# A change to a kernel

A Trainium2 kernel in Tile for eight cores. Each change is traced through the code before it is run; then its result is given, and at the end why.

## The inputs

From the reference program:

~~~python
D_MODEL = 1024
BATCH = 1
SEQ = 256
DEPTH = 1
GRID_W = 64
CTX_LEN = 256
N_HEADS = 8
N_KV_HEADS = 2
Q_PER_KV = N_HEADS // N_KV_HEADS
HEAD_DIM = 64
ATTN_WIDTH = N_HEADS * HEAD_DIM
KV_WIDTH = N_KV_HEADS * HEAD_DIM
WINDOW = 128
ATTN_BLOCK = 128
SGU_HEADS = 8
SGU_HEAD_DIM = 64
SGU_WIDTH = SGU_HEADS * SGU_HEAD_DIM
SGU_CHUNK = 128
MIX_WIDTH = ATTN_WIDTH + SGU_WIDTH
KV_START = ATTN_WIDTH
KV_END = ATTN_WIDTH + 2 * KV_WIDTH
IN_WIDTH = KV_END + 2 * SGU_WIDTH
N_EXPERTS = 32
TOP_K = 4
D_FF_EXPERT = 1024
SWIGLU_LIMIT = 7.0
SWIGLU_ALPHA = 1.702
MOE_BLOCK = 256
ROPE_THETA = 10000.0
EPS = 1e-6
N_MOD = 6
kernel_name = "hybrid_swa_sgu_moe_dit_block"
_drawn_inputs = setup_float32
def setup_float32(seed: int = 0) -> dict:
    key = jax.random.key(0)
    ks = jax.random.split(key, 27)
    f32 = jnp.float32
    def nrm(k, shape, scale):
        return jax.random.normal(k, shape, f32) * scale
    def gain(k, shape):
        return 1.0 + 0.02 * jax.random.normal(k, shape, f32)
    L = DEPTH
    return {
        "x": nrm(ks[0], (BATCH, SEQ, D_MODEL), 1.0),
        "c": nrm(ks[1], (BATCH, D_MODEL), 1.0),
        "ctx": nrm(ks[2], (BATCH, CTX_LEN, D_MODEL), 1.0),
        "c_ctx": nrm(ks[3], (D_MODEL,), 1.0),
        "w_ada": nrm(ks[4], (L, D_MODEL, N_MOD * D_MODEL), 0.5 * D_MODEL ** -0.5),
        "b_ada": nrm(ks[5], (L, N_MOD * D_MODEL), 0.02),
        "g_pre_mix": gain(ks[6], (L, D_MODEL)),
        "g_post_mix": gain(ks[7], (L, D_MODEL)),
        "g_pre_ffn": gain(ks[8], (L, D_MODEL)),
        "g_post_ffn": gain(ks[9], (L, D_MODEL)),
        "w_in": nrm(ks[10], (L, D_MODEL, IN_WIDTH), D_MODEL ** -0.5),
        "b_in": nrm(ks[11], (L, IN_WIDTH), 0.02),
        "attn_sink": nrm(ks[12], (L, N_HEADS), 0.5),
        "sgu_ln_g": gain(ks[13], (L, SGU_WIDTH)),
        "sgu_ln_b": nrm(ks[14], (L, SGU_WIDTH), 0.02),
        "sgu_w": nrm(ks[15], (L, SGU_HEADS, SGU_CHUNK, SGU_CHUNK), SGU_CHUNK ** -0.5),
        "sgu_b": gain(ks[16], (L, SGU_HEADS, SGU_CHUNK)),
        "g_attn_out": gain(ks[17], (L, ATTN_WIDTH)),
        "g_sgu_out": gain(ks[18], (L, SGU_WIDTH)),
        "w_out": nrm(ks[19], (L, MIX_WIDTH, D_MODEL), MIX_WIDTH ** -0.5),
        "b_out": nrm(ks[20], (L, D_MODEL), 0.02),
        "w_router": nrm(ks[21], (L, D_MODEL, N_EXPERTS), D_MODEL ** -0.5),
        "b_router": nrm(ks[22], (L, N_EXPERTS), 0.01),
        "w_gate_up": nrm(ks[23], (L, N_EXPERTS, D_MODEL, 2 * D_FF_EXPERT), D_MODEL ** -0.5),
        "b_gate_up": nrm(ks[24], (L, N_EXPERTS, 2 * D_FF_EXPERT), 0.02),
        "w_down": nrm(ks[25], (L, N_EXPERTS, D_FF_EXPERT, D_MODEL), D_FF_EXPERT ** -0.5),
        "b_down": nrm(ks[26], (L, N_EXPERTS, D_MODEL), 0.02),
    }
def setup_float32(seed=0):
    import zlib
    import numpy as np
    out = dict(_drawn_inputs(seed))
    spreads = {}
    factors = {'g_pre_mix': 3.45,
     'g_post_mix': 3.133,
     'g_post_ffn': 8.0,
     'attn_sink': 8.0,
     'sgu_ln_g': 5.034,
     'sgu_ln_b': 4.182,
     'sgu_b': 8.0,
     'g_attn_out': 6.46,
     'g_sgu_out': 4.519,
     'b_out': 4.286,
     'b_router': 3.298,
     'b_gate_up': 8.0,
     'b_down': 8.0}
    for name, (base, spread) in spreads.items():
        noise = np.random.default_rng([zlib.crc32(name.encode()), seed]).standard_normal(out[name].shape)
        drawn = base * np.exp(spread * noise) if base else spread * noise
        out[name] = jnp.asarray(drawn.astype(out[name].dtype))
    for name, factor in factors.items():
        out[name] = (out[name] * factor).astype(out[name].dtype)
    return out
def setup_inputs():
    return {k: jnp.asarray(v).astype(jnp.bfloat16) for k, v in setup_float32(0).items()}
~~~

## The kernel

This version passes the check below. Parts that the changes do not touch are left out, as marked.

~~~python
import numpy as np
import ml_dtypes
from contextlib import ExitStack
import concourse.bass as bass
import concourse.tile as tile
from concourse import mybir
BF = mybir.dt.bfloat16
F32 = mybir.dt.float32
F32R = mybir.dt.float32r
ACT = mybir.ActivationFunctionType
ALU = mybir.AluOpType
AX = mybir.AxisListType
ET = mybir.EngineType
PSUM = bass.MemoryType.PSUM
GROUPS = [list(range(8))]
ALL8 = ("core_a", "core_b", "hbm")
EPS = 1e-6
C = 128
CS = 96
NW = 14
NPRE = 29
def input_shard_spec():
    return {
        "sgu_w": (None, ALL8, None, None),
        "sgu_b": (None, ALL8, None),
        "sgu_ln_g": (None, ALL8),
        "sgu_ln_b": (None, ALL8),
        "attn_sink": (None, ALL8),
        "w_gate_up": (None, ALL8, None, None),
        "b_gate_up": (None, ALL8, None),
        "w_down": (None, ALL8, None, None),
        "b_down": (None, ALL8, None),
    }
def f32_consts():
    n = np.arange(256)
    inv = (10000.0 ** (-np.arange(16, dtype=np.float32) / 16)).astype(np.float32)
    ar = (n // 64).astype(np.float32)[:, None] * inv
    ac = (n % 64).astype(np.float32)[:, None] * inv
    cos = np.concatenate([np.cos(ar), np.cos(ar), np.cos(ac), np.cos(ac)], 1)
    sin = np.concatenate([-np.sin(ar), np.sin(ar), -np.sin(ac), np.sin(ac)], 1)
    tab = np.stack([cos, sin], 0).astype(np.float32)
    keys = np.zeros((4, 128, 2, 64), np.float32)
    keys[:, 0:64, 0] = 1
    keys[:, 64:128] = tab.reshape(2, 4, 64, 64).transpose(1, 2, 0, 3)
    return tab.reshape(2, 2, 128, 64).transpose(2, 0, 1, 3).reshape(128, 256).copy(), keys.reshape(4, 128, 128)
def row_consts():
    r = np.zeros((32, 8 * 128 + 256 + 5), np.float32)
    for a in range(4):
        for half in range(2):
            for j in range(4):
                c = 128 * (2 * a + half) + 32 * j
                r[8 * a + 2 * j + half, c:c + 32] = 1
    r[0:4, 1024:1088] = [[1], [0], [1], [0]]
    r[0:4, 1088:1152] = [[0], [1], [0], [1]]
    r[0:4, 1152:1280] = [[0], [1], [0], [1]]
    r[16:24, 1280] = 1
    r[:, 1281:1285] = np.arange(32)[:, None] % 4 == np.arange(4)[None, :]
    return r[:, 0:1024].astype(ml_dtypes.bfloat16), r[:, 1024:].copy()
def bf_consts():
    p = np.arange(128)
    m0 = np.where(p[None, :] > p[:, None], -1e30, 0.0)
    m1 = np.where(p[None, :] < p[:, None], -1e30, 0.0)
    lstrict = (p[:, None] < p[None, :]).astype(np.float32)
    iota = np.broadcast_to(p[None, :], (128, 128))
    sel32 = (p[:, None] % 32 == p[None, :] % 32).astype(np.float32)
    bsel = np.zeros((128, 128))
    for j in range(4):
        bsel[j, 32 * j:32 * j + 32] = 1
    return np.concatenate([m0, m1, lstrict, iota, sel32, bsel], 1).astype(ml_dtypes.bfloat16)
def kernel(tc, ins, outs):
    nc = tc.nc
    out = outs[0]
    V, S, G, T = nc.vector, nc.scalar, nc.gpsimd, nc.tensor
    pid = nc.partition_id()
    fcq, fck = f32_consts()
    fc_d = nc.inline_tensor(fcq, name="f32_consts")
    fk_d = nc.inline_tensor(fck, name="key_consts")
    rsb, rsf = row_consts()
    rs_d = nc.inline_tensor(rsb, name="row_sel")
    rc_d = nc.inline_tensor(rsf, name="row_consts")
    bc_d = nc.inline_tensor(bf_consts(), name="bf_consts")
    with ExitStack() as es:
        cp = es.enter_context(tc.tile_pool(name="cp", bufs=1))
        wp = es.enter_context(tc.tile_pool(name="wp", bufs=1))
        es.enter_context(tc.manual_schedule(engines={ET.PE, ET.DVE, ET.Activation, ET.SP}))
        def wunit(name, dt=BF):
            return wp.tile([128, 4096 if dt is BF else 2048], dt, tag="w", bufs=NW, name=name)
        def W(shape, dt, name):
            return cp.tile(shape, dt, name=name)
        warm = W([128, 1], F32, "warm")
        V.memset(warm[:], 0.0)
        crow = W([16, 128], BF, "crow")
        nc.scalar.dma_start(crow[0:8, :], ins["c_ctx"][:].rearrange("(k p) -> k p", p=128))
        nc.scalar.dma_start(crow[8:16, :], ins["c"][0, :].rearrange("(k p) -> k p", p=128))
        S.activation(warm[:], warm[:], ACT.Tanh)
        wa_src = ins["w_ada"][0].rearrange("(k p) n -> p k n", p=128)
        wadaA = wunit("wadaA")[:, 0:2048].rearrange("p (k n) -> p k n", k=8)
        winst = []
        def wload(dst, src, depth=4, after=None):
            i = nc.sync.dma_start(dst, src)
            deps = [winst[-depth]] if len(winst) >= depth else []
            for d in deps + ([after] if after is not None else []):
                tc.add_manual_dep(i.ins, d.ins.name,
                                  mybir.DependencyInfo(mybir.DependencyClass.Sync, mybir.DependencyReason.DATA),
                                  reason="bound the loads in flight")
            winst.append(i)
        for m in range(2):
            wload(wadaA[:, 4 * m:4 * m + 4, :], wa_src[:, 4 * m:4 * m + 4, bass.ds(pid * 256, 256)], depth=3)
        kvh = pid // 4
        quarter = pid % 4
        xin = wunit("xin")[:].rearrange("p (t d) -> p t d", t=4)
        nc.sync.dma_start(xin[0:64, 2, :], ins["ctx"][0, bass.ds(quarter * 64, 64), :])
        nc.sync.dma_start(xin[64:128, 2, :], ins["x"][0, bass.ds(quarter * 64, 64), :])
        badar = W([1, 768], BF, "badar")
        nc.scalar.dma_start(badar[:, 0:256], ins["b_ada"][:, bass.ds(pid * 256, 256)])
        nc.scalar.dma_start(badar[:, 256:768], ins["b_ada"][:, bass.ds(2048 + pid * 512, 512)])
        vrow = W([1, 161], BF, "vrow")
        brow = W([1, 320], BF, "brow")
        bfull = W([1, 1792], BF, "bfull")
        nc.scalar.dma_start(bfull[:], ins["b_in"][:])
        rc = W([32, 261], F32, "rc")
        msel = W([32, 8, 128], BF, "msel")
        wsg = W([128, 128], BF, "wsg")
        rowsB = W([81, 128], BF, "rowsB")
        nc.scalar.dma_start(rowsB[0:8, :], ins["g_pre_mix"][0].rearrange("(q p) -> q p", p=128))
        win = wunit("win")[:, 0:2560].rearrange("p (k n) -> p k n", k=8)
        w_in = ins["w_in"][0].rearrange("(k p) n -> p k n", p=128)
        offs = [512 + kvh * 64, 640 + kvh * 64, pid * 64, 768 + pid * 64, 1280 + pid * 64]
        def load_win(i):
            wload(win[:, :, 64 * i:64 * i + 64], w_in[:, :, bass.ds(offs[i], 64)], depth=5)
        wload(xin[:, 0:2, :], ins["x"][0].rearrange("(t p) d -> p t d", p=128), depth=3)
        for dst, src in ((wsg[:], ins["sgu_w"][0, 0]), (rowsB[8:16, 0:64], ins["g_attn_out"][0].rearrange("(h c) -> h c", c=64)),
                         (rowsB[8:16, 64:128], ins["g_sgu_out"][0].rearrange("(h c) -> h c", c=64)), (rowsB[80:81, :], ins["sgu_b"][0]),
                         (rowsB[16:80, :], ins["b_gate_up"][0].rearrange("e (c p) -> (e c) p", p=128))):
            nc.sync.dma_start(dst, src)
        for i in range(5):
            load_win(i)
            if i == 1:
                nc.sync.dma_start(rc[:], rc_d[:])
        rope = W([128, 2, 2, 64], F32, "rope")
        ropek = W([128, 2, 64], F32, "ropek")
        nc.sync.dma_start(ropek[:], fk_d[bass.ds(quarter, 1), :, :].rearrange("o p (a n) -> p (o a) n", a=2))
        nc.sync.dma_start(rope[:], fc_d[:].rearrange("p (a t n) -> p a t n", a=2, t=2))
        bcst = W([128, 768], BF, "bcst")
        nc.sync.dma_start(bcst[:], bc_d[:])
        wadaB = wunit("wadaB")[:].rearrange("p (k n) -> p k n", k=8)
        nc.sync.dma_start(msel[:], rs_d[:].rearrange("p (a n) -> p a n", a=8))
        for m in range(4):
            wload(wadaB[:, 2 * m:2 * m + 2, :], wa_src[:, 2 * m:2 * m + 2, bass.ds(2048 + pid * 512, 512)], depth=5)
        mask = [bcst[:, 0:128], bcst[:, 128:256]]
        lstrict, iota, sel32b, bsel = (bcst[:, 128 * i:128 * i + 128] for i in (2, 3, 4, 5))
        identb = W([128, 128], BF, "identb")
        G.memset(identb[:], 1.0)
        G.affine_select(identb[:], identb[:], pattern=[[-1, 128]], compare_op=ALU.is_equal, fill=0.0, base=0, channel_multiplier=1)
        onesb = W([128, 512], BF, "onesb")
        V.memset(onesb[:], 1.0)
        hi4 = W([1, 4], BF, "hi4")
        V.memset(hi4[:], 0.0)
        V.memset(hi4[:, 0:2], 1.0)
        mh = W([128, 4], F32, "mh")
        V.memset(mh[:], -0.5)
        grow = W([32, 128], BF, "grow")
        V.memset(grow[:], 1.0)
        def gl_(dst, src):
            nc.gpsimd.dma_start(dst, src)
# ... lines 166 to 172 left out
        gall_ = W([128, 2, 32], BF, "gall_")
        kall_ = W([128, 2, 32], BF, "kall_")
        colB = W([128, 81], F32, "colB")
        sel32 = W([128, 128], F32, "sel32")
# ... lines 177 to 195 left out
        pp = pes.enter_context(tc.tile_pool(name="pp", bufs=1))
        def P_(shape, dt, name):
            return pp.tile(shape, dt, name=name)
# ... lines 199 to 213 left out
        with tc.tile_pool(name="psA", bufs=1, space=PSUM) as ps:
            def small(name, dt=F32, n=512):
                return ps.tile([128, n], dt, tag="s", bufs=1, name=name)
            pdum = ps.tile([128, 512], F32, name="pdum")
            def keep_warm(n):
                for _ in range(n):
                    T.matmul(pdum[:], onesb[:, 0:128], onesb[:], start=True, stop=True)
            keep_warm(5)
            V.tensor_copy(identf[:], identb[:])
# ... lines 223 to 236 left out
            with tc.collective(replica_groups=GROUPS, shared_outs=[mA_[:]], sems=1) as cc:
                (recv,) = cc.sems
                T.matmul(pmA[0:4, 0:256], hi4[:], badar[:, 0:256], start=True, stop=False)
                for k in range(8):
                    T.matmul(pmA[0:4, 0:256], cl[:, k, :], wadaA[:, k, :], start=False, stop=k == 7)
                V.tensor_copy(msA[:], pmA[0:4, 0:256])
                cc.remote_dma_broadcast_einops(mA_[:], msA[:], remote_sem=recv, repeat="R m (a f) -> S (R a) m f", sizes={"a": 2})
                cc.wait_inc(recv, 16, acquire=[mA_[:]])
            pq = [ps.tile([128, 512], F32, name=f"pq{t}") for t in range(2)]
# ... lines 246 to 251 left out
            def xtrans(ts, name):
                pt = ps.tile([128, 2048], BF, tag="x", bufs=2, name=name)
                for i, t in enumerate(ts):
                    for k in range(8):
                        o = 1024 * i + 128 * k
                        T.transpose(pt[:, o:o + 128], xin[:, t, 128 * k:128 * k + 128], identb[:])
                return pt[:].rearrange("p (t k n) -> p t k n", t=2, k=8)
            def xsq(t):
                S.activation(sq[:], xin[:, t, :], ACT.Square, accum_out=ss[:, t:t + 1])
# ... lines 261 to 272 left out
            def small_load(dst, src):
                i = nc.gpsimd.dma_start(dst, src)
                tc.add_manual_dep(i.ins, mSi.ins.name,
                                  mybir.DependencyInfo(mybir.DependencyClass.Sync, mybir.DependencyReason.DATA),
                                  reason="behind the first exchange")
# ... lines 278 to 285 left out
            S.copy(wsT[:], pw[:, 0:128])
            T.matmul(pq[1][:, 256:417], onesb[0:1, 0:128], vrow[:], start=True, stop=True)
            V.tensor_scalar(rst[:, 0:3], ss[:, 0:3], 1.0 / 1024, EPS, op0=ALU.mult, op1=ALU.add)
            G.tensor_tensor(rstd[:, 0:3], rst[:, 0:3], mh[:, 0:3], op=ALU.pow)
# ... lines 290 to 303 left out
            def w_hi(k):
                S.mul(wx[:, 0, k, :], win[:, k, 128:320], aS[:, 1, k:k + 1])
            def w_lo(k):
                V.scalar_tensor_tensor(wx[:, 1, k, :], win[:, k, 128:320], aS[:, 1, k:k + 1], wx[:, 0, k, :], op0=ALU.mult, op1=ALU.subtract)
            def tk_mul(q):
                V.tensor_tensor(tk[:, 4 * q:4 * q + 4, :].rearrange("p k (m n) -> p k m n", m=2),
                                ptk[:, 0, 4 * q:4 * q + 4, :].rearrange("p k (m n) -> p k m n", m=2),
                                aS[:, :, 4 * q:4 * q + 4].rearrange("p m k -> p k m").unsqueeze(3).to_broadcast([128, 4, 2, 64]), op=ALU.mult)
            def tk_hi(q):
                S.copy(hk[:, 0, 4 * q:4 * q + 4, :], tk[:, 4 * q:4 * q + 4, :])
            def tk_lo(q):
                V.tensor_sub(hk[:, 1, 4 * q:4 * q + 4, :], tk[:, 4 * q:4 * q + 4, :], hk[:, 0, 4 * q:4 * q + 4, :])
            def shift(o, n, sel):
                pc4 = small("pc4")
                for kk in range(8):
                    T.matmul(pc4[0:4, 0:n], sh4[:, kk, :], win[:, kk, o:o + n], start=kk == 0, stop=kk == 7)
                S.copy(c4[:, o:o + n], pc4[0:4, 0:n])
            def shift_b(o, n, sel):
                pcb = small("pcb")
                T.matmul(pcb[:, 0:n], sel, c4[:, o:o + n], start=True, stop=False)
                T.matmul(pcb[:, 0:n], onesb[0:1, 0:128], brow[:, o:o + n], start=False, stop=True)
                S.copy(cbx[:, o:o + n], pcb[:, 0:n])
            tk_mul(0)
# ... lines 327 to 336 left out
            pkv = ps.tile([128, 1024], F32, tag="x", bufs=2, name="pkv")
            for k in range(4):
                T.matmul(pkv[:, 0:128], hk[:, 0, k, :], win[:, k, 0:128], start=k == 0, stop=False)
            shift_b(0, 128, cselk)
            tk_lo(0)
            for k in range(4, 8):
                T.matmul(pkv[:, 0:128], hk[:, 0, k, :], win[:, k, 0:128], start=False, stop=False)
            w_hi(2)
            shift_b(128, 192, cselx)
# ... lines 346 to 348 left out
            for k in range(8):
                T.matmul(pkv[:, 0:128], hk[:, 1, k, :], win[:, k, 0:128], start=False, stop=k == 7)
            w_lo(0)
            w_lo(1)
            w_lo(2)
            def proj(k):
                for t in range(2):
                    for v in range(2):
                        T.matmul(pq[t][:, 0:192], xTb[:, k, 128 * t:128 * t + 128], wx[:, v, k, :],
                                 start=k == 0 and v == 0, stop=k == 7 and v == 1)
# ... lines 359 to 379 left out
            for t in range(2):
                S.mul(uvp[:, t, :], pq[t][:, 64:192], rstd[:, t:t + 1])
        def expert_units(e, us=None, ds_=None):
            old, us, ds_, pc_ = (us, ds_), us or [], ds_ or [], []
            for i, c0 in enumerate((0, 1024, 512, 1536)):
# ... lines 385 to 410 left out
        with tc.tile_pool(name="ps", bufs=1, space=PSUM) as ps:
            def bank(name, dt=F32, n=512):
                return ps.tile([128, n], dt, tag="b", bufs=7, name=name)
            pdum = ps.tile([128, 512], F32, name="pdumb")
            COS, SIN = rope[:, 0], rope[:, 1]
# ... lines 416 to 432 left out
            def mod_mm(ks):
                for k in ks:
                    if k == 0:
                        T.matmul(pmB[0:4, :], hi4[:], badar[:, 256:768], start=True, stop=False)
                    T.matmul(pmB[0:4, :], cl[:, k, :], wadaB[:, k, :], start=False, stop=k == 7)
            pqT = bank("pqT")
            pkT = bank("pkT")
# ... lines 440 to 466 left out
            with tc.collective(replica_groups=GROUPS, shared_outs=[sall[:], mB_[:], orecv[:]], sems=3) as cc:
# ... lines 468 to 474 left out
                PT = [P_([128, 2, 512], BF, f"PT{n}") for n in range(2)]
                den = P_([128, 4], F32, "den")
                def scores(n):
                    T.matmul(pss[n][:], qT[:, 128 * n:128 * n + 128], kT[:], start=True, stop=False)
                    b = 2 - 2 * n
                    T.matmul(pss[n][:].rearrange("p (r z s) -> p r z s", r=4, z=2)[:, b:b + 2, 1, :], identb[:],
                             mask[n].rearrange("p (r s) -> p r s", r=2), start=False, stop=True)
                def smax(n):
                    V.tensor_reduce(mx[:, n:n + 1], pss[n][:], axis=AX.X, op=ALU.max)
                    V.tensor_scalar(nm[:, n:n + 1], mx[:, n:n + 1], -0.125, nsink[:], op0=ALU.mult, op1=ALU.min)
                    S.activation(Pm[n][:], pss[n][:], ACT.Exp, bias=nm[:, n:n + 1], scale=0.125, accum_out=den[:, n:n + 1])
# ... lines 486 to 499 left out
                BO = P_([128, 512], F32, "BO")
# ... lines 501 to 506 left out
                def early_consts():
                    pbo = bank("pbo")
                    T.matmul(pbo[:, 0:256], bsel[0:4, :], borow[:], start=True, stop=True)
                    for j in range(4):
                        T.matmul(pbo[32 * j:32 * j + 32, 256:512], identb[0:32, 0:32], xown[:, 256 * j:256 * j + 256], start=True, stop=True, tile_position=(0, 32 * j))
                    return pbo
                for j in range(4):
# ... lines 514 to 527 left out
                psa = bank("psa")
                T.matmul(psa[:, 0:4], sall[:], sel4, start=True, stop=True)
                mv = P_([128, 4], F32, "mv")
                m2 = P_([128, 2], F32, "m2")
# ... lines 532 to 539 left out
                def pv(n):
                    for j in range(4):
                        for v in range(2):
                            T.matmul(po[n][:, 0:64], PT[n][:, 0, 128 * j:128 * j + 128], vhl[:, j, v, :], start=j == 0 and v == 0, stop=False)
                    if n == 1:
                        keep_warm(3)
                    for j in range(4):
                        T.matmul(po[n][:, 0:64], PT[n][:, 1, 128 * j:128 * j + 128], vhl[:, j, 0, :], start=False, stop=j == 3)
                V.tensor_sub(PT[1][:, 1, :], ppt[1][:], PT[1][:, 0, :])
                pv(0)
# ... lines 550 to 558 left out
                pmx = bank("pmx")
                T.matmul(pmx[:, 0:128], wsT[:], vn[:].rearrange("p t c -> p (t c)"), start=True, stop=True)
                V.scalar_tensor_tensor(osend[:, :, 64:128], pmx[:, 0:128].rearrange("p (t c) -> p t c", t=2), colB[:, 80:81], gu,
                                       op0=ALU.add, op1=ALU.mult)
# ... lines 563 to 582 left out
                def modrow(a):
                    for hf in range(2):
                        o = 256 * (a % 2) + 128 * hf
                        for v in range(2):
                            T.matmul(pmod[a // 2][:, o:o + 128], msel[:, 2 * a + hf, :], modh[:, v, :], start=v == 0, stop=v == 1)
                keep_warm(3)
                cc.wait_inc(sem_o, 16, acquire=[orecv[:]])
            gcat = colB[:, 8:16]
            pon = bank("pon")
            for h in range(8):
                T.transpose(pon[:, 32 * h:32 * h + 32], orecv[:, h, :], identf[0:32, 0:32])
            so = P_([32, 2], F32, "so")
            jk2 = sq[0:32, 0:512].rearrange("p (h c) -> p h c", h=8)
            jk3 = sq[0:32, 512:1024].rearrange("p (h c) -> p h c", h=8)
            S.activation(jk2, orecv[:, :, 0:64], ACT.Square, accum_out=so[:, 0:1])
            onT = P_([128, 8, 32], F32, "onT")
            onh = P_([128, 8, 32], BF, "onh")
            onl = P_([128, 8, 32], BF, "onl")
            V.tensor_tensor(onT[:], pon[:, 0:256].rearrange("p (h t) -> p h t", h=8), gcat.unsqueeze(2).to_broadcast([128, 8, 32]), op=ALU.mult)
            V.tensor_copy(onh[:], onT[:])
            V.tensor_sub(onl[:], onT[:], onh[:])
            V.scalar_tensor_tensor(jk3, orecv[:, :, 64:128], 1.0, orecv[:, :, 64:128], op0=ALU.mult, op1=ALU.mult, accum_out=so[:, 1:2])
            pmix = [bank("pmixa"), bank("pmixs")]
            pso = bank("pso")
            def mixmm(hl, w):
                for h in range(8):
                    for q in range(2):
                        for j in range(4):
                            T.matmul(pmix[q][32 * j:32 * j + 32, 0:256], w[64 * q:64 * q + 64, h, :],
                                     wov[h // 4][64 * q:64 * q + 64, h % 4, 256 * j:256 * j + 256],
                                     start=(h == 0 and hl == 0), stop=(h == 7 and hl == 1), tile_position=(64 * q, 32 * j))
            keep_warm(3)
            mixmm(0, onh)
            T.matmul(pso[:, 0:2], sel32[0:32, :], so[:], start=True, stop=True)
            sob = P_([128, 2], F32, "sob")
            V.tensor_scalar(sob[:], pso[:, 0:2], 1.0 / 512, EPS, op0=ALU.mult, op1=ALU.add)
            ro = P_([128, 2], F32, "ro")
            G.tensor_tensor(ro[:], sob[:], mh[:, 0:2], op=ALU.pow)
            mixmm(1, onl)
            modrow(0)
            modrow(1)
            S.copy(A1[:], pmod[0][:, 0:256])
            S.copy(SH2[:], pmod[0][:, 256:512])
            for i in range(16):
                w = s2h if i < 8 else s2l
                T.matmul(pcl[0:32, 0:32], w[:, i % 8, :], wrt[:, i % 8, :], start=i == 0, stop=i == 15)
            mix = P_([128, 256], F32, "mix")
            V.scalar_tensor_tensor(mix[:], pmix[0][:, 0:256], ro[:, 0:1], BO[:, 0:256], op0=ALU.mult, op1=ALU.add)
            V.scalar_tensor_tensor(mix[:], pmix[1][:, 0:256], ro[:, 1:2], mix[:], op0=ALU.mult, op1=ALU.add)
            sqj = P_([128, 256], F32, "sqj")
            def sumsq(src, name):
                s1 = P_([128, 1], F32, name + "s")
                S.activation(sqj[:], src[:], ACT.Square, accum_out=s1[:])
                pr = bank(name + "p")
                return s1, pr
            def rnorm(s1, pr, name):
                T.matmul(pr[:, 0:1], sel32[:], s1[:], start=True, stop=True)
                s2 = P_([128, 1], F32, name + "m")
                V.tensor_scalar(s2[:], pr[:, 0:1], 1.0 / 1024, EPS, op0=ALU.mult, op1=ALU.add)
                r = P_([128, 1], F32, name + "r")
                G.tensor_tensor(r[:], s2[:], mh[:, 0:1], op=ALU.pow)
                return r
            mA = P_([128, 256], F32, "mA")
            s1, pr = sumsq(mix, "n1")
            V.tensor_mul(mA[:], mix[:], A1[:])
            r1 = rnorm(s1, pr, "n1")
            modrow(2)
            modrow(3)
            S.copy(SC2[:], pmod[1][:, 0:256])
            S.copy(A2[:], pmod[1][:, 256:512])
            V.scalar_tensor_tensor(xmid[:], mA[:], r1[:], BO[:, 256:512], op0=ALU.mult, op1=ALU.add)
            xS = P_([128, 256], F32, "xS")
            phT = bank("phT")
            hTh = P_([128, 2, 128], BF, "hTh")
            hTl = P_([128, 2, 128], BF, "hTl")
            phv = phT[:, 0:256].rearrange("p (h t) -> p h t", h=2)
            s1, pr = sumsq(xmid, "n2")
            V.tensor_mul(xS[:], xmid[:], SC2[:])
            keep_warm(3)
            r2 = rnorm(s1, pr, "n2")
            for h in range(2):
                T.transpose(phT[:, 128 * h:128 * h + 128], xS[:, 128 * h:128 * h + 128], identf[:])
            keep_warm(2)
            S.copy(hTh[:], phv)
            cbl = P_([32, 32], F32, "cbl")
            V.tensor_add(cbl[:], pcl[0:32, 0:32], vb[0:32, 129:161])
            h2b = P_([128, 256], BF, "h2b")
            V.tensor_sub(hTl[:], phv, hTh[:])
            plg = bank("plg")
            for i, w in enumerate((hTh, hTl)):
                for j in range(4):
                    for h in range(2):
                        T.matmul(plg[0:32, 0:32], w[:, h, 32 * j:32 * j + 32], wrt[:, 2 * j + h, :],
                                 start=i + j + h == 0, stop=i == 1 and j == 3 and h == 1)
            gsend = P_([32, 32], BF, "gsend")
            ksend = P_([32, 32], BF, "ksend")
            lg = P_([32, 32], F32, "lg")
            v8 = P_([32, 8], F32, "v8")
            nv = P_([32, 1], F32, "nv")
            ex = P_([32, 32], F32, "ex")
            gm = P_([32, 32], F32, "gm")
            gs = P_([32, 1], F32, "gs")
            with tc.collective(replica_groups=GROUPS, shared_outs=[hall[:], gall_[:], kall_[:]], sems=3) as cc:
                recv, recg, reck = cc.sems
                h2i = V.scalar_tensor_tensor(h2b[:], xS[:], r2[:], SH2[:], op0=ALU.mult, op1=ALU.add)
                def send_h2(j):
                    cc.remote_dma_broadcast_einops(hall[:, :, 256 * j:256 * j + 256], h2b[32 * j:32 * j + 32, :], remote_sem=recv,
                                                   repeat="R (t i) f -> S (R i) t f", sizes={"t": 2})
                send_h2(0)
                send_h2(1)
                V.scalar_tensor_tensor(lg[:], plg[0:32, 0:32], r2[0:32, :], cbl[:], op0=ALU.mult, op1=ALU.add)
                V.max(v8[:], lg[:])
                V.tensor_scalar(ksend[:], lg[:], v8[:, 3:4], None, op0=ALU.is_ge)
                cc.remote_dma_broadcast_einops(kall_[:], ksend[:], remote_sem=reck, repeat="R (t i) f -> S (R i) t f", sizes={"t": 2})
                send_h2(2)
                send_h2(3)
                V.tensor_scalar_mul(nv[:], v8[:, 0:1], -1.0)
                S.activation(ex[:], lg[:], ACT.Exp, bias=nv[:])
                V.scalar_tensor_tensor(gm[:], lg[:], v8[:, 3:4], ex[:], op0=ALU.is_ge, op1=ALU.mult, accum_out=gs[:])
                V.reciprocal(gs[:], gs[:])
                gsi = V.tensor_scalar_mul(gsend[:], gm[:], gs[:])
                cc.remote_dma_broadcast_einops(gall_[:], gsend[:], remote_sem=recg, repeat="R (t i) f -> S (R i) t f", sizes={"t": 2})
                keep_warm(12)
                cc.wait_inc(reck, 16, acquire=[kall_[:]])
                cc.wait_inc(recv, 64, acquire=[hall[:]])
                cc.wait_inc(recg, 16, acquire=[gall_[:]])
        def wrest(a, b):
            for i in range(a, b):
                wload(*pieces[i], after=gsi if i == NPRE else None)
        wrest(NPRE, 4 * NW)
        pes.close()
        with tc.tile_pool(name="mp", bufs=1) as mp, \
                tc.tile_pool(name="py", bufs=1, space=PSUM) as py, \
                tc.tile_pool(name="pw", bufs=1, space=PSUM) as pw_:
            def bank(name, dt=F32, n=512, tag="g"):
                return pw_.tile([128, n], dt, tag=tag, bufs=2, name=name)
            def M_(shape, dt, name, bufs=1):
                return mp.tile(shape, dt, name=name, bufs=bufs)
            y = [[py.tile([128, 512], F32, name=f"y{t}{h}") for h in range(2)] for t in range(2)]
            go = M_([128, 2, 4], F32, "go")
            goh = M_([128, 2, 4], F32, "goh")
            mk = M_([128, 2, 4], BF, "mk")
            gob = M_([128, 2, 4], BF, "gob")
            off_ = M_([128, 2, 4], F32, "off_")
            V.tensor_copy(mk[:], kall_[:, :, bass.ds(pid * 4, 4)])
            pp0 = bank("pos", tag="d")
            T.matmul(pp0[:, 0:4], lstrict, mk[:, 0, :], start=True, stop=True)
            T.matmul(pp0[:, 4:8], onesb[:, 0:128], mk[:, 0, :], start=True, stop=False)
            T.matmul(pp0[:, 4:8], lstrict, mk[:, 1, :], start=False, stop=True)
            T.matmul(pp0[:, 8:12], onesb[:, 0:128], mk[:, 0, :], start=True, stop=False)
            T.matmul(pp0[:, 8:12], onesb[:, 0:128], mk[:, 1, :], start=False, stop=True)
            V.tensor_scalar(off_[:], mk[:], -1024.0, 1024.0, op0=ALU.mult, op1=ALU.add)
            pos = M_([128, 2, 4], F32, "pos")
            V.tensor_add(pos[:], pp0[:, 0:8].rearrange("p (t e) -> p t e", t=2), off_[:])
            oh = M_([128, 2, 4, C], BF, "oh")
            og = M_([128, 2, 4, C], BF, "og")
            cmax = M_([1, 1], F32, "cmax")
            cf = M_([1, 8], F32, "cf")
            c2 = M_([1, 2], F32, "c2")
            cnt = M_([1, 1], mybir.dt.int32, "cnt")
            def onehot(e):
                for t in range(2):
                    V.tensor_scalar(oh[:, t, e, :], iota, pos[:, t, e:e + 1], None, op0=ALU.is_equal)
            def gather(ohe, c):
                xg = M_([128, 8, C], BF, "xg", 2)
                for q in range(2):
                    pxg = bank("pxg")
                    for k in range(4):
                        kk = 4 * q + k
                        for t in range(2):
                            T.matmul(pxg[:, c * k:c * k + c], hall[:, t, 128 * kk:128 * kk + 128], ohe[:, t, 0:c], start=t == 0, stop=t == 1)
                    (V.tensor_copy if q == 0 else S.copy)(xg[:, 4 * q:4 * q + 4, 0:c], pxg[:, 0:4 * c].rearrange("p (k n) -> p k n", k=4))
                return xg
            onehot(0)
            def warm_pe(n):
                for _ in range(n):
                    T.matmul(y[1][1][:], onesb[:, 0:128], onesb[:], start=True, stop=True)
            warm_pe(2)
            xg = gather(oh[:, :, 0, :], C)
            V.tensor_copy(go[:], gall_[:, :, bass.ds(pid * 4, 4)])
            V.tensor_scalar_mul(goh[:], go[:], 0.5)
            V.tensor_copy(gob[:], go[:])
            onehot(1)
            V.tensor_scalar(cf[:, 0:4], pp0[0:1, 8:12], float(C), None, op0=ALU.is_gt)
            V.tensor_scalar(cf[:, 5:8], pp0[0:1, 9:12], float(CS), None, op0=ALU.is_gt)
            V.tensor_copy(cf[:, 4:5], cf[:, 0:1])
            V.tensor_reduce(c2[:], cf[:].rearrange("p (a b) -> p a b", a=2), axis=AX.X, op=ALU.max)
            V.tensor_reduce(cmax[:], c2[:], axis=AX.X, op=ALU.add)
            V.tensor_copy(cnt[:], cmax[:])
            for e in range(4):
                for t in range(2):
                    G.tensor_scalar(og[:, t, e, :], iota, pos[:, t, e:e + 1], goh[:, t, e:e + 1], op0=ALU.is_equal, op1=ALU.mult)
            gT = M_([4, 256], BF, "gT")
            def gu_mm(pt, w, xg, c):
                for f in range(4):
                    for k in range(8):
                        T.matmul(pt[:, c * f:c * f + c], w[:, k, 128 * f:128 * f + 128], xg[:, k, 0:c], start=k == 0, stop=k == 7)
            def gate(e, ug, xg, half, c):
                pg = bank("pg")
                gu_mm(pg, ug[2 * half], xg, c)
                gc = M_([128, 4, C], F32, "gc", 2)[:, :, 0:c]
                th = M_([128, 4, C], F32, "th", 2)[:, :, 0:c]
                bc = 16 + 16 * e + 4 * half
                for p in (0, 2):
                    for f in (p, p + 1):
                        V.tensor_scalar(gc[:, f, :], pg[:, c * f:c * f + c], colB[:, bc + f:bc + f + 1], 7.0, op0=ALU.add, op1=ALU.min)
                    S.activation(th[:, p:p + 2, :], gc[:, p:p + 2, :], ACT.Tanh, scale=0.851)
                return gc, th
            def up(e, ug, xg, act, half, c, gt):
                gc, th = gt
                pu = bank("pu")
                gu_mm(pu, ug[2 * half + 1], xg, c)
                uc = M_([128, 4, C], F32, "uc", 2)[:, :, 0:c]
                bc = 24 + 16 * e + 4 * half
                for p in (0, 2):
                    for f in (p, p + 1):
                        S.activation(uc[:, f, :], pu[:, c * f:c * f + c], ACT.Identity, bias=colB[:, bc + f:bc + f + 1])
                    u_, g_, t_ = uc[:, p:p + 2, :], gc[:, p:p + 2, :], th[:, p:p + 2, :]
                    V.tensor_scalar(u_, u_, 7.0, -7.0, op0=ALU.min, op1=ALU.max)
                    V.scalar_tensor_tensor(g_, u_, 1.0, g_, op0=ALU.add, op1=ALU.mult)
                    V.scalar_tensor_tensor(act[:, 4 * half + p:4 * half + p + 2, 0:c], t_, 1.0, g_, op0=ALU.add, op1=ALU.mult)
            def down(pd, ud, act, half, c, rows=False):
                fs = range(4 * half, 4 * half + 4)
                for h, f in ([(h, f) for f in fs for h in range(2)] if rows else [(h, f) for h in range(2) for f in fs]):
                    T.matmul(pd[h][0:c, :], act[:, f, 0:c], ud[half][:, f % 4, 512 * h:512 * h + 512], start=f == 0, stop=f == 7)
            def evac(pd, c):
                ys = M_([128, 1024], BF, "ys", 2)
                V.tensor_copy(ys[0:c, 0:512], pd[0][0:c, :])
                S.copy(ys[0:c, 512:1024], pd[1][0:c, :])
                return ys
            def banks_d():
                return [bank("pd0", tag="d"), bank("pd1", tag="d")]
            def slots_T(oge):
                st_ = M_([128, 256], BF, "sT", 2)
                pt = bank("psT", BF, 1024, "d")
                for t in range(2):
                    T.transpose(pt[:, 128 * t:128 * t + 128], oge[:, t, :], identb[:])
                S.copy(st_[:], pt[:, 0:256])
                return st_
            def combine(st_, ys, c, last=False):
                for h in range(2):
                    for t in range(2):
                        T.matmul(y[t][h][:], st_[0:c, 128 * t:128 * t + 128], ys[0:c, 512 * h:512 * h + 512], start=False, stop=last)
            def new_act():
                return M_([128, 8, C], BF, "act", 2)
            act = new_act()
            warm_pe(2)
            gt = gate(0, wgu[0], xg, 0, C)
            up(0, wgu[0], xg, act, 0, C, gt)
            onehot(2)
            onehot(3)
            pgt = bank("pgt", BF, 1024, "d")
            for t in range(2):
                T.transpose(pgt[0:4, 128 * t:128 * t + 128], gob[:, t, :], identb[:])
            S.copy(gT[:], pgt[0:4, 0:256])
            st_ = slots_T(og[:, :, 0, :])
            gt = gate(0, wgu[0], xg, 1, C)
            up(0, wgu[0], xg, act, 1, C, gt)
            for t in range(2):
                for h in range(2):
                    T.matmul(y[t][h][:], gT[:, 128 * t:128 * t + 128], bdn[:, 512 * h:512 * h + 512], start=True, stop=False)
            pd = banks_d()
            down(pd, wdn[0], act, 0, C)
            xg = gather(oh[:, :, 1, :], C)
            down(pd, wdn[0], act, 1, C)
            ys = evac(pd, C)
            wrest(4 * NW, 80)
            most = nc.values_load(cnt[0:1, 0:1], min_val=0, max_val=2)
            def rest(xg, ys, st_, c, more):
                act = new_act()
                gt = gate(1, wgu[1], xg, 0, c)
                combine(st_, ys, C)
                for e in (1, 2, 3):
                    up(e, wgu[e], xg, act, 0, c, gt)
                    st_ = slots_T(og[:, :, e, :])
                    gt = gate(e, wgu[e], xg, 1, c)
                    up(e, wgu[e], xg, act, 1, c, gt)
                    if e == 1:
                        for p_ in pieces[80:]:
                            nc.sync.dma_start(*p_)
                    pd = banks_d()
                    down(pd, wdn[e], act, 0, c, e == 3)
                    if e < 3:
                        xg = gather(oh[:, :, e + 1, :], c)
                    down(pd, wdn[e], act, 1, c, e == 3)
                    ys = evac(pd, c)
                    if e < 3:
                        act = new_act()
                        gt = gate(e + 1, wgu[e + 1], xg, 0, c)
                    combine(st_, ys, c, e == 3 and not more)
                if more:
                    for e in range(4):
                        ug, ud, pc_ = expert_units(e, wgu[2], wdn[2])
                        for p_ in pc_:
                            nc.sync.dma_start(*p_)
                        oh2 = M_([128, 2, C], BF, "oh2")
                        og2 = M_([128, 2, C], BF, "og2")
                        for t in range(2):
                            V.tensor_scalar(oh2[:, t, :], iota, float(C), pos[:, t, e:e + 1], op0=ALU.add, op1=ALU.is_equal)
                            V.tensor_scalar_mul(og2[:, t, :], oh2[:, t, :], goh[:, t, e:e + 1])
                        xg = gather(oh2, C)
                        act = new_act()
                        for h in range(2):
                            up(e, ug, xg, act, h, C, gate(e, ug, xg, h, C))
                        st_ = slots_T(og2)
                        pd = banks_d()
                        down(pd, ud, act, 0, C)
                        down(pd, ud, act, 1, C)
                        combine(st_, evac(pd, C), C, last=e == 3)
                pf = bank("pf")
                yb = [M_([128, 2, 512], BF, f"yb{h}") for h in range(2)]
                yr = [M_([32, 8, 512], BF, f"yr{h}") for h in range(2)]
                with tc.collective(replica_groups=GROUPS, shared_outs=[yr[0][:], yr[1][:]], sems=2) as cc:
                    for h in range(2):
                        for t in range(2):
                            (V.tensor_copy if t == 0 else S.copy)(yb[h][:, t, :], y[t][h][:])
                        cc.remote_dma_broadcast_einops(yr[h][:], yb[h][:], remote_sem=cc.sems[h], rearrange="R (S i) t f -> S (t i) R f")
                    pdm = bank("pdm")
                    for _ in range(8):
                        T.matmul(pdm[:], onesb[:, 0:128], onesb[:], start=True, stop=True)
                    for h in range(2):
                        cc.wait_inc(cc.sems[h], 16, acquire=[yr[h][:]])
                        for r in range(8):
                            for j in range(2):
                                jj = 2 * h + j
                                T.matmul(pf[32 * jj:32 * jj + 32, 0:256], identb[0:32, 0:32], yr[h][:, r, 256 * j:256 * j + 256], start=r == 0, stop=r == 7, tile_position=(0, 32 * jj))
                s1 = M_([128, 1], F32, "s1")
                sqf = M_([128, 256], F32, "sqf")
                S.activation(sqf[:], pf[:, 0:256], ACT.Square, accum_out=s1[:])
                fA = M_([128, 256], F32, "fA")
                pr = bank("prf")
                T.matmul(pr[:, 0:1], sel32[:], s1[:], start=True, stop=True)
                V.tensor_mul(fA[:], pf[:, 0:256], A2[:])
                s2 = M_([128, 1], F32, "s2")
# ... lines 917 to 922 left out
                with tc.collective(replica_groups=GROUPS, shared_outs=[o[:] for o in oall], sems=4) as cc:
# ... lines 924 to 927 left out
                    for j in range(4):
                        cc.wait_inc(cc.sems[j], 16, acquire=[oall[j][:]])
                        nc.sync.dma_start(ov[:, :, 256 * j:256 * j + 256], oall[j][:])
            with tc.If(most > 0, preferred_fallthrough_block=False) as cmp:
                with tc.If(most > 1, preferred_fallthrough_block=False) as cmp2:
                    rest(xg, ys, st_, C, True)
                with cmp2.Else():
                    rest(xg, ys, st_, C, False)
            with cmp.Else():
                rest(xg, ys, st_, CS, False)
~~~

## The check

Each version is built for the chip and then run in the instruction-level simulator with its race detector on. The run must end, and the outputs must be finite and agree with the reference within bounds. A version can fail by a data race, a semaphore race, a deadlock, NaN or inf, wrong values, a read of memory that it has not written, or a refusal by the build. The simulator fills memory that was never written with NaN and refuses most reads of bytes that still belong to an earlier tile. Tile gives a tile its slot at its first write; tiles of one tag take their slots in the order in which the code first writes them, while other ready work may be reordered; a deadlock over slots is found when the kernel is built. The race detector takes semaphore waits and drains, with what follows from them, as order. Queue order serves between TensorE's matmuls and transposes, except in the row-tile case below; on another engine it does not order a compute instruction's write after an earlier compute instruction's read, whatever the distance. It also counts as data races, when nothing orders them, two engines on one PSUM bank and 32-partition quadrant, reads included; two matmuls from different row tiles of one tiling mode into one bank and quadrant; and two Pool instructions in which different Q7 cores both read or both write the same 16 partitions, the cores being counted from each operand's start partition. A wait on an engine's compute instruction covers its earlier compute instructions. Most reads of SBUF or PSUM bytes last written under another tensor's name are refused, padding included.

## Change 1, to the kernel above

~~~diff
--- before.py
+++ after.py
@@ -16,7 +16,7 @@
 ALL8 = ("core_a", "core_b", "hbm")
 EPS = 1e-6
 C = 128
-CS = 96
+CS = 64
 NW = 14
 NPRE = 29
 def input_shard_spec():
~~~

### Trace

1. There is one hunk: `CS = 96` becomes `CS = 64`. Two printed lines use it: the threshold `V.tensor_scalar(cf[:, 5:8], pp0[0:1, 9:12], float(CS), None, op0=ALU.is_gt)` and the call `rest(xg, ys, st_, CS, False)`. Inside that call, `c` sets column spans in banks of tags "g" and "d", in `xg`, `gc`, `th`, `uc` and `act`, and the rows of `pd`, `ys` and `st_`. Allocated shapes use `C`, so no tile, tag or semaphore is resized. Parts of `rest` and `expert_units` are left out.

2. Does the branch choice still guard the narrow path? `cf[:, 0:4]` holds count > 128 for four experts, `cf[:, 4:5]` copies expert 0's flag, and `cf[:, 5:8]` holds count > 64 for experts 1 to 3. `c2` is the max of each half and `cmax` is the sum. All flags zero gives 0. A count of 70 on expert 2 gives 0+1 = 1. Any count above 128 gives 1+1 = 2. Value 0 therefore means expert 0 has at most 128 tokens and the others at most 64. A count of exactly 64 is not greater, and its positions run 0 to 63, inside `0:c`. `min_val=0, max_val=2` still holds, so no token is dropped.

3. Expert 0 is finished before the branch with `C`: `gate(0, wgu[0], xg, 0, C)`, `evac(pd, C)`, and inside `rest`, `combine(st_, ys, C)`. All 128 slot rows are used there. `xg` for expert 1 comes from `gather(oh[:, :, 1, :], C)`, and the narrow path reads `xg[:, k, 0:64]`, a subset already written.

4. Expert 1, trip by trip at c = 64. `gu_mm` writes `pt[:, 64*f:64*f+64]`, columns 0 to 255, 1 KiB of a 2 KiB bank. The four groups start one after another, each completing k = 0..7 before the next, so a later start clearing bits harms no open group. `gate` reads `pg[:, 64*f:64*f+64]`, exactly those columns. `gc`, `th` and `uc` are cut to 64 and written for f = 0..3 before the pair operations read them. `act[:, 4*half+p:..., 0:64]` covers all eight f over the two halves.

5. `down` writes `pd[h][0:64, :]` with M = 64 from column 0: quadrants 0 and 1. Does `evac` read beyond? `V.tensor_copy(ys[0:c, 0:512], pd[0][0:c, :])` and the scalar copy stop at row 64. `combine` reads `ys[0:64]`, so the unwritten rows 64 to 127 are never touched.

6. `gather` for experts 2 and 3 fills `pxg[:, 64*k:64*k+64]` for k = 0..3 and copies `pxg[:, 0:256]` viewed as (4, 64) into `xg[:, 4q:4q+4, 0:64]`. The written and read spans agree.

7. A new hardware shape is in `combine`: `st_[0:64, ...]` makes K = 64, a contraction that fits a 64-row tile, where K = 96 did not. Could it be a different row tile into the same `y` bank? Every operand starts at partition 0, so no second row tile of that 64-row mode writes `y`. The Trainium skill says matmuls complete in program order and places the collision between different row tiles of one tiling mode. `y[t][h]` already takes `gT` with K = 4 and then K = 128 from expert 0, so short and full contractions are already accumulated in that bank.

8. Accumulation: `start=True` on `gT` sets the bits over all 128 output partitions and 512 columns. The K = 64 matmuls still write M = 128, N = 512 with `start=False`, so they add. `last` is set at e = 3.

9. `slots_T` still transposes 128 columns into `st_`. Rows 64 to 127 would be zero at these counts and are skipped, so the sum is unchanged.

10. Divergence: loads average 256*4/32 = 32 tokens, so counts above 64 are plausible on some core, and that core takes `rest(..., C, False)` while others take the narrow one. Does the exchange match? Each path sends the same shapes (`yb`, `yr`) and waits for 16; the tags in `mp` have the same names and shapes on both sides. How the builder numbers the semaphores of collectives in separate branches is not printed, so this stays as residual risk. The structure, with `most` computed per core, allows cores to differ.

11. Weighing: guard, spans and accumulation agree at 64. The riskiest new access is the K = 64 `combine` into `y`, closed by operands starting at partition 0. The remaining doubt is cores in different branches, which would show as a deadlock. Forecast: it should pass.

Verdict before the run: it passes the check (chance of passing: 77 in 100).

### Result

The version deadlocked.

~~~text
concourse.bass_interp.DeadlockException: Deadlock detected!
 Core 2 deadlocked waiting for Sem132 (DMAHOSTGEN3_88), sem=64 is_ge 80 in instruction I-8450
 Core 2 deadlocked waiting for Sem123 (PE_88), sem=1753 is_ge 1793 in instruction I-3858
~~~

## Trying a fix

Core 2 wants `Sem132` at 80 and holds 64: 16 are missing. `PE_88` stands at 1753 of 1793; 40 is the 8 `pdm` plus 32 `pf` matmuls, so `PE` is likely held before the first read of `yr`. `CS = 64` lowers the threshold in `cf[:, 5:8]`, and `most` is per core, so core 2 and some peers likely enter different arms. Each call of `rest` builds its own two collectives, whose semaphores and ready signals likely differ between arms; cores in different arms then never meet. Step 10 left this open. The repair must make all cores run the same final exchanges: split `rest` before `pf` and run that tail, both collectives included, once after the join. A count common to all cores would also agree, but gives up the narrow arm too often.

~~~diff
--- before.py
+++ after.py
@@ -890,4 +890,5 @@
                         down(pd, ud, act, 1, C)
                         combine(st_, evac(pd, C), C, last=e == 3)
+            def finish():
                 pf = bank("pf")
                 yb = [M_([128, 2, 512], BF, f"yb{h}") for h in range(2)]
@@ -936,2 +937,3 @@
             with cmp.Else():
                 rest(xg, ys, st_, CS, False)
+            finish()
~~~

Both collectives exist once, after the join, so every core uses the same semaphores and `yr` and `oall` buffers whichever arm it took. The tail reads `y`, `A2` and `sel32`, all made outside `rest`; tags and sizes stay as they were. New risks are a left-out tail line that uses a local of `rest`, and how slots and the open dependences on `y` pass the join. Both look small, so a pass is likely. Chance of passing: 82 in 100.

The patched version passed the check.

The pass bears out that the exchanges inside the arms caused the deadlock; on a chip it was not run. The patch cures it: cores may still differ in `most`, yet meet in one tail. It gives up interleaving that tail with an arm. A condition counted from all of `kall_`, which every core holds alike, would be another repair. "held before the first read of `yr`" leaves 32 matmuls, not 40: the 8 `pdm` ones come earlier and read only `onesb`.

## Why change 1 failed

The deciding rule is that every core must enter the same collective. The run with one shared tail bears it out. The messages print neither `most` nor the arm that any core took. What protected the lines at 96 was data: presumably every core then got the same `most`. The program was built and hung while running; a chip would likely hang too (not run).

The trace in hindsight. Step 10 reached the place and let it go. It saw that "that core takes `rest(..., C, False)` while others take the narrow one", then took equal shapes, tags and the count 16 as a match. Its last sentence, "The structure, with `most` computed per core, allows cores to differ", inferred safety from the passing code. In the printed code two `with tc.collective` blocks are traced per call of `rest`, with three calls in three arms, and `most` comes from a slice at `pid * 4`; nothing makes it equal across cores. In the patched version `most` may still differ, but no collective stands inside an arm.

Step 2 proved the guard right for each core's own tokens and never asked whether the eight values of `most` agree. Its arithmetic, and the 32-token average of step 10, recount correctly. Step 11 named the true risk but ranked it below the `combine` access, in which no run showed a fault. Step 1 is wrong in one point that decided nothing: no column span of a bank of tag "d" depends on `c`; only the rows of `pd` do.

To carry over. When a change moves a threshold that picks a branch containing a collective, check that every core computes the condition from the same data, or that the collective stands after the join. Equal shapes and counts in the arms do not make the exchanges meet.
